# Layer with windowed and differential attention, gates, projections and norms

A Trainium2 kernel in raw Bass, and a series of changes to it. Each change is traced through the code, then its result is given.

`make_plan` builds one list of steps, and each engine's block walks it in order, emitting only its own part of each step; semaphores order the engines. The weights come as `NT` = 26 projection tiles and `KD` = 8 output tiles: sync loads tile n into slot n % 2 of `w_raw`, scalar rounds it to the high part, and a subtraction on another engine gives the low part. The tensor engine projects half tiles into PSUM, scalar writes them to `raw` (gate halves through a tanh), and rotary halves are swapped by DMA into `swp` and combined with `cos` and `sin`. 48 windows of scores, softmax, transposes and value products are interleaved with these projections. Gating, the output projection and a final norm close the kernel.

## The inputs

The reference program's inputs, by name, type and shape:

~~~text
x: float32 [1, 1024, 1024]
norm_w: float32 [1, 1024]
w_in: float32 [1, 1024, 3328]
sinks: float32 [1, 8]
lambda_q1: float32 [1, 64]
lambda_k1: float32 [1, 64]
lambda_q2: float32 [1, 64]
lambda_k2: float32 [1, 64]
subln_w: float32 [1, 128]
w_o: float32 [1, 1024, 1024]
final_norm_w: float32 [1024]
~~~

## The kernel

This version passes the check below. Parts that the changes do not touch are left out, as marked.

~~~python
from contextlib import ExitStack
import numpy as np
import concourse.bass as bass
from concourse import mybir
F32 = mybir.dt.float32
F32R = mybir.dt.float32r
ALU = mybir.AluOpType
ACT = mybir.ActivationFunctionType
AX_X = mybir.AxisListType.X
P = 128
S = 1024
D = 1024
HD = 64
KD = D // P
NS = S // P
HALF = 512
NEG = -1e30
CHUNK = 64
NB = 4
SCALE = HD ** -0.5
LAMBDA_INIT = 0.8 - 0.6
NORM_EPS = 1e-6
SUBLN_EPS = 1e-5
QA, KA, VA, GA, QB, KB, VB, GB = 0, 512, 640, 768, 1280, 1792, 2304, 2816
def weight_tiles():
    tiles = [("kb", 0), ("qb", 0), ("vb", 0)]
    for h, beside in zip(range(1, NB), (("va", 0), ("gb", 0), ("gb", 1))):
        tiles += [("kb", h), ("vb", h), ("qb", h), beside]
    tiles += [("qa", t) for t in range(4)] + [("ka", 0), ("gb", 2), ("gb", 3)] + [("ga", t) for t in range(4)]
    return tiles
TILES = weight_tiles()
NT = len(TILES)
STACKED = ("qb", "kb")
PROLOGUE = 4
WA = NB * NS
COLUMNS = {"qa": QA, "ka": KA, "va": VA, "ga": GA, "qb": QB, "kb": KB, "vb": VB, "gb": GB}
def make_plan():
    plan, waiting = [], []
    def project(half, a=0, b=3 * KD):
        plan.append(("proj", half, a, b))
    def after(half):
        plan.append(("copy", half))
        if half[1] == 1 and half[0] + 2 < NT:
            plan.append(("split", half[0] + 2))
        settle()
        waiting.append(half)
    def settle():
        for half in waiting:
            plan.append(("place", half))
            if TILES[half[0]][0] in STACKED:
                plan.append(("stack", half))
        waiting.clear()
    plan += [("xsquare", s) for s in range(3)] + [("xnorm", 0), ("split", 0)]
    for s in range(NS):
        plan += [("xsquare", s + 3)] if s + 3 < NS else []
        plan += [("xnorm", s + 1)] if s + 1 < NS else []
        plan += [("xturn", s)]
        plan += [("split", 1)] if s == 2 else []
        if s >= 3:
            half, a = [((0, 0), 0), ((0, 0), 12), ((1, 0), 0), ((1, 0), 12), ((0, 1), 0)][s - 3]
            project(half, a, 12 + a if s < NS - 1 else 24)
            if s != 3 and s != 5:
                after(half)
    plan += [("lambda",)]
    for half in ((1, 1), (2, 0), (2, 1)):
        project(half)
        after(half)
        if half == (2, 0):
            plan += [("scores", 0, 0), ("scores", 0, 1)]
    plan += [("softmax", 0)]
    fills = []
    for h in range(1, NB):
        n = 3 + 4 * (h - 1)
        fills += [[x] for x in ((n, 0), (n, 1), (n + 1, 0), (n + 1, 1), (n + 2, 0), (n + 3, 0), (n + 2, 1), (n + 3, 1))]
    n = 3 + 4 * (NB - 1)
    fills += [[(n + t, 0), (n + t, 1)] for t in range(4)]
    fills += [[(t, h)] for t in range(n + 4, NT) for h in range(2)]
    steps = WA + 2 * NS
    fills += [[] for _ in range(steps - len(fills))]
    windowed_gates = 0
    for w in range(steps):
        fill = fills[w]
        if fill:
            project(fill[0], 0, 12 if len(fill) == 1 else 24)
        if w + 1 < steps:
            plan += [("scores", w + 1, m) for m in range(2) if w + 1 < WA or m == (w + 1) % 2]
        if len(fill) == 2:
            after(fill[0])
        plan += [("turns", w)]
        if fill:
            project(fill[-1], 12 if len(fill) == 1 else 0, 24)
        if w + 1 < steps:
            plan += [("softmax", w + 1)]
        if fill:
            after(fill[-1])
        else:
            settle()
        plan += [("values", w)]
        if not fill and w >= WA:
            done = sum(st[0] == "split" for st in plan)
            plan += [("split", n) for n in range(done, min(done + 2, NT + KD))]
            ready = (w - WA + 1) // 2
            plan += [("gate", i) for i in range(windowed_gates, min(windowed_gates + 2, ready))]
            windowed_gates = min(windowed_gates + 2, ready)
    settle()
    plan += [("gate", i) for i in range(windowed_gates, NS)]
    done = sum(st[0] == "split" for st in plan)
    plan += [("split", n) for n in range(done, NT + KD)]
    plan += [("msplit", 0), ("msplit", 1)]
    for i in range(NS):
        plan += [("out", i), ("result", i)]
        plan += [("msplit", i + 2)] if i + 2 < NS else []
    return plan
PLAN = make_plan()
def build(nc, x, norm_w, w_in, sinks, lq1, lk1, lq2, lk2, subln_w, w_o, final_w, cos_t, sin_t, out):
    x_rows = x.rearrange("b (i p) d -> p (b i) d", p=P)
    out_rows = out.rearrange("b (i p) d -> p (b i) d", p=P)
    w_cols = w_in.rearrange("l (k p) c -> p (l k) c", p=P)
    with ExitStack() as ctx:
        def keep(name, shape, dt=F32):
            return ctx.enter_context(nc.sbuf_tensor(name, shape, dt))
        ident = keep("ident", [P, P])
        w_raw = keep("w_raw", [P, 2, KD, P])
        w_hi = keep("w_hi", [P, 2, KD, P], F32R)
        w_lo = keep("w_lo", [P, 2, KD, P], F32R)
        o_b = keep("o_b", [P, NB, NS, P])
        raw = keep("raw", [P, 2, HALF])
        swp = keep("swp", [P, 2, HALF])
        o_sq = keep("o_sq", [P, 4, P])
# ... lines 130 to 145 left out
        with ExitStack() as early:
            def first(name, shape, dt=F32):
                return early.enter_context(nc.sbuf_tensor(name, shape, dt))
# ... lines 149 to 155 left out
            aT = first("aT", [P, 2, HALF])
            cos = first("cos", [P, S])
            sin = first("sin", [P, S])
            xT_hi = first("xT_hi", [P, KD, S], F32R)
            xT_lo = first("xT_lo", [P, KD, S], F32R)
        with ExitStack() as tail:
            def last_of(name, shape, dt=F32):
                return tail.enter_context(nc.sbuf_tensor(name, shape, dt))
# ... lines 164 to 180 left out
        def psum(name, shape):
            return ctx.enter_context(nc.psum_tensor(name, shape, F32))
# ... lines 183 to 187 left out
        def sem(name):
            return ctx.enter_context(nc.semaphore(name))
# ... lines 190 to 243 left out
        def count(n, kinds):
            return sum(k in kinds for k in kind_of[:n])
        ROTARY, VALUE, GATE = ("qa", "ka", "qb", "kb"), ("va", "vb"), ("ga", "gb")
        def bank_no(n):
            return n % 4 if n < PROLOGUE or n > n_attention else 4
        def bank(n):
            b = bank_no(n)
            return pP[:, :] if b == 4 else pS[:, b // 2, (b % 2) * HALF:(b % 2 + 1) * HALF]
# ... lines 252 to 266 left out
        def turns_of(w):
            return [t for t in att_turns if t[1] == w]
        def turns_read(n, kinds):
            return sum(t[0] in kinds for t in turns[:n + 1])
        def wait_bank_free(pe, n):
            earlier = [j for j in range(n) if bank_no(j) == bank_no(n)]
            if earlier:
                pe.wait_ge(copy_ok, earlier[-1] + 1)
                if kind_of[earlier[-1]] in GATE:
                    pe.wait_ge(gate_ok, count(earlier[-1] + 1, GATE))
            if n > n_attention:
                pe.wait_ge(exp_ok[bank_no(n) // 2], WA + NS)
        def wait_stage_free(eng, n):
# ... lines 280 to 289 left out
            else:
                eng.wait_ge(rope_ok, count(n - 1, ROTARY))
        def swaps(n):
            return 64 * sum(kind_of[j] in ROTARY for j in range(n % 2, n + 1, 2))
        def stacked(n):
            return 16 * sum({"kb": 4, "qb": 8}.get(kind_of[j], 0) for j in range(n % 2, n + 1, 2))
        def tile_done(kind, j, half=1):
            return number[(TILES.index((kind, j)), half)] + 1
        def o_visit(w):
            return w // 4 if w < WA else NS + w - WA
        def visit(w):
            return w if w < WA else WA + (w - WA) // 2
        def o_stat(stat, v):
            return stat[:, 2 + v // 2, 4 * (v % 2):4 * (v % 2) + 4]
        def columns_a(i):
            return (P, P) if i == 0 else (CHUNK, P + CHUNK)
        block = ctx.enter_context(nc.Block())
        @block.sync
        def _(sp):
            def load_w(n):
                if n >= NT + KD:
                    return
                if n >= 2:
                    sp.wait_ge(w_hi_ok, n - 1)
                    sp.wait_ge(w_lo_ok, n - 1)
                b = n % 2
                if n >= NT:
                    e = n - NT
                    dst = w_raw[:, b].rearrange("p k c -> p (k c)")
                    for g in range(2):
                        r = g * 4 * HD + e * HD if e < 4 else e * P + g * HD
                        sp.dma_start(dst[g * HD:(g + 1) * HD], w_o[0, r:r + HD, :]).then_inc(w_in_s[b], 16)
                    return
                kind, j = TILES[n]
                for g in range(2):
                    if kind in ("qa", "ga"):
                        c = COLUMNS[kind] + g * 4 * HD + j * HD
                        sp.dma_start(w_raw[:, b, :, g * HD:(g + 1) * HD], w_cols[:, :, c:c + HD]).then_inc(w_in_s[b], 16)
                    else:
                        c = COLUMNS[kind] + j * P
                        k = slice(g * KD // 2, (g + 1) * KD // 2)
                        sp.dma_start(w_raw[:, b, k, :], w_cols[:, k, c:c + P]).then_inc(w_in_s[b], 16)
            sp.dma_start(x_in[:, 0, :], x_rows[:, 0, :]).then_inc(x_in_s[0], 16)
            sp.dma_start(norm_row, norm_w[0:1, :].broadcast_to([P, D])).then_inc(norm_in, 16)
            for b in range(1, 4):
                sp.dma_start(x_in[:, b, :], x_rows[:, b, :]).then_inc(x_in_s[b], 16)
            load_w(0)
            load_w(1)
            for dst, src in ((lam_in[:, 0], lq1[0:1, :].broadcast_to([P, HD])),
                             (lam_in[:, 1], lk1[0:1, :].broadcast_to([P, HD])),
                             (lam_in[:, 2], lq2[0:1, :].broadcast_to([P, HD])),
                             (lam_in[:, 3], lk2[0:1, :].broadcast_to([P, HD])),
                             (sub_w[:], subln_w.rearrange("l e -> e l")),
                             (sink[:], sinks[0:1, :].broadcast_to([P, 8]))):
                sp.dma_start(dst, src).then_inc(const_in, 16)
            sp.dma_start(cos[:], cos_t).then_inc(table_in, 16)
            sp.dma_start(sin[:], sin_t).then_inc(table_in, 16)
            for st in PLAN:
                if st[0] == "xturn" and st[1] + 4 < NS:
                    s = st[1] + 4
                    sp.wait_ge(turn_ok, 2 * st[1] + 2)
                    sp.dma_start(x_in[:, s % 4, :], x_rows[:, s, :]).then_inc(x_in_s[s % 4], 16)
                if st[0] == "split":
                    load_w(st[1] + 2)
                if st[0] == "copy" and TILES[st[1][0]][0] in ROTARY:
                    n = number[st[1]]
                    sp.wait_ge(copy_ok, n + 1)
                    for q in range(4):
                        to, fr = 32 * q, 32 * (q ^ 1)
                        sp.dma_start(swp[to:to + 32, n % 2, :], raw[fr:fr + 32, n % 2, :]).then_inc(swap_s[n % 2], 16)
                if st[0] == "stack":
                    (t, half), n = st[1], number[st[1]]
                    kind, j = TILES[t]
                    frames = slice(half * HALF, (half + 1) * HALF)
                    low, high = slice(0, HD), slice(HD, P)
                    hi, lo = swp[:, n % 2, :], raw[:, n % 2, :]
                    sp.wait_ge(stack_lo, count(n + 1, STACKED))
                    if kind == "kb":
                        if j >= 2:
                            for m in range(2):
                                sp.wait_ge(scores_ok[m], NS * (j - 1))
                        k = kb[:, j % 2].bitcast(F32)
                        copies = [(k[low, 0, frames], hi[low]), (k[high, 0, frames], lo[low]),
                                  (k[low, 1, frames], lo[high]), (k[high, 1, frames], hi[high])]
                    else:
                        if j >= 1:
                            for m in range(2):
                                sp.wait_ge(scores_ok[m], NS * (j - 1) + 4 * (half + 1))
                        q = qb[:].bitcast(F32)
                        copies = [(q[low, 0, 0, frames], hi[low]), (q[low, 1, 0, frames], lo[low]),
                                  (q[high, 0, 0, frames], lo[low]), (q[high, 1, 0, frames], hi[low]),
                                  (q[low, 0, 1, frames], lo[high]), (q[low, 1, 1, frames], hi[high]),
                                  (q[high, 0, 1, frames], hi[high]), (q[high, 1, 1, frames], lo[high])]
                    for dst, src in copies:
                        sp.dma_start(dst, src).then_inc(stack_s[n % 2], 16)
                if st == ("msplit", 0):
                    sp.wait_ge(rope_ok, count(len(projs), ROTARY))
                    sp.dma_start(fin_w[:], final_w.rearrange("(o d) -> o d", o=1).broadcast_to([P, D])).then_inc(fin_in, 16)
                    sp.wait_ge(av_ok, len(att_turns))
                    for b in range(2):
                        sp.dma_start(x_again[:, b, :], x_rows[:, b, :]).then_inc(x_again_s[b], 16)
# ... lines 391 to 399 left out
        def _(pe):
            def turn(t, blocks):
                n = turn_no[t]
                if n >= 2 and turns[n - 2][0] in ("x", "o"):
                    pe.wait_ge(turn_dve, turns_read(n - 2, ("x", "o")))
                elif n >= 2:
                    pe.wait_ge(turn_act, turns_read(n - 2, ("a", "v")))
                for k, src in enumerate(blocks):
                    tr = pe.transpose(pT[:, n % 2, k * P:(k + 1) * P], src, ident[:])
                tr.then_inc(turn_ok, 1)
            pe.wait_ge(const_ok, 1)
            for st in PLAN:
# ... lines 412 to 416 left out
                if st[0] == "proj":
                    (t, half), a, b = st[1:]
                    n = number[st[1]]
                    if a == 0:
                        if half == 0:
                            pe.wait_ge(w_hi_ok, t + 1)
                            pe.wait_ge(w_lo_ok, t + 1)
                        if t == 0:
                            pe.wait_ge(turn_dve, NS * (half + 1))
# ... lines 426 to 506 left out
                if st[0] == "out":
                    i = st[1]
                    b = i % 2
                    if i == 0:
                        for m in range(2):
                            pe.wait_ge(exp_ok[m], WA + NS)
                        pe.wait_ge(w_hi_ok, NT + KD)
                        pe.wait_ge(w_lo_ok, NT + KD)
                    if i >= 2:
                        pe.wait_ge(y_ok, i - 1)
# ... lines 517 to 525 left out
        def _(act):
            def copy(out_, in_, scale=1.0):
                return nc.scalar.activation(out_, in_, ACT.Copy, scale=scale)
            for st in PLAN:
# ... lines 530 to 546 left out
                if st[0] == "split":
                    n = st[1]
                    act.wait_ge(w_in_s[n % 2], 32 * (n // 2 + 1))
                    if n < NT:
                        if n >= 2:
                            act.wait_ge(proj_ok, number[(n - 2, 1)] + 1)
                        copy(w_hi[:, n % 2], w_raw[:, n % 2]).then_inc(w_hi_ok, 1)
                    else:
                        if n == NT:
                            act.wait_ge(proj_ok, len(projs))
                        copy(wo_hi[:, n - NT, :], w_raw[:, n % 2].rearrange("p k c -> p (k c)")).then_inc(w_hi_ok, 1)
                if st[0] == "copy":
                    n = number[st[1]]
                    act.wait_ge(proj_ok, n + 1)
                    wait_stage_free(act, n)
                    if kind_of[n] in GATE:
                        nc.scalar.activation(raw[:, n % 2, :], bank(n), ACT.Tanh, scale=0.5).then_inc(copy_ok, 1)
                    else:
                        copy(raw[:, n % 2, :], bank(n), SCALE if kind_of[n][0] == "q" else 1.0).then_inc(copy_ok, 1)
                if st[0] == "stack":
                    n = number[st[1]]
                    act.wait_ge(rope_ok, count(n + 1, ROTARY))
                    copy(swp[:, n % 2, :].bitcast(F32R), raw[:, n % 2, :]).then_inc(stack_hi, 1)
                if st[0] == "place" and TILES[st[1][0]][0] in VALUE:
                    n = turn_no[("v", st[1])]
# ... lines 572 to 621 left out
                if st[0] == "msplit":
                    i = st[1]
                    if i == 0:
                        act.wait_ge(av_ok, len(att_turns))
                        act.wait_ge(turn_dve, turns_read(len(turns) - 1, ("x", "o")))
                    act.wait_ge(mixa_ok, i + 1)
                    if i >= 2:
# ... lines 629 to 639 left out
        def _(dve):
            chain = [0]
            def link(ins):
                chain[0] += 1
                ins.then_inc(dve_chain, 1)
                dve.wait_ge(dve_chain, chain[0])
            for st in PLAN:
                if st[0] == "lambda":
                    dve.wait_ge(const_in, 16 * 6)
                    for j in range(2):
                        nc.vector.tensor_tensor_reduce(out=lam_junk[:, j], in0=lam_in[:, 2 * j], in1=lam_in[:, 2 * j + 1], scale=1.0,
                                                       scalar=0.0, op0=ALU.mult, op1=ALU.add,
                                                       accum_out=lam_s[:, j:j + 1]).then_inc(lam_dot, 1)
                    link(nc.vector.tensor_scalar(neg_sink[:], sink[:], -1.0, None, ALU.mult))
                    link(nc.vector.tensor_scalar(sub_ws[:], sub_w[:], (1.0 - LAMBDA_INIT) * 0.5, None, ALU.mult))
                    dve.wait_ge(lam_exp, 1)
                    link(nc.vector.tensor_tensor(lam_s[:, 4:5], lam_s[:, 2:3], lam_s[:, 3:4], ALU.subtract))
                    link(nc.vector.tensor_scalar(neg_lam[:], lam_s[:, 4:5], -1.0, -LAMBDA_INIT, ALU.mult, ALU.add))
                if st[0] == "xnorm":
                    s = st[1]
                    if s == 0:
                        dve.wait_ge(norm_in, 16)
                    dve.wait_ge(x_rstd, s + 1)
                    nc.vector.scalar_tensor_tensor(out=x_in[:, s % 4, :], in0=x_in[:, s % 4, :], scalar=rstd[:, 0, s:s + 1],
                                                   in1=norm_row, op0=ALU.mult, op1=ALU.mult).then_inc(x_norm, 1)
                if st[0] == "xturn":
                    s = st[1]
                    for r in range(2):
                        n = turn_no[("x", s, r)]
                        dve.wait_ge(xhi_ok, 2 * s + r + 1)
                        hi = xT_hi[:, 4 * r:4 * r + 4, s * P:(s + 1) * P]
                        nc.vector.tensor_tensor(xT_lo[:, 4 * r:4 * r + 4, s * P:(s + 1) * P],
                                                pT[:, n % 2, :].rearrange("p (k s) -> p k s", k=4),
                                                hi.bitcast(F32), ALU.subtract).then_inc(turn_dve, 1)
                if st[0] == "copy" and TILES[st[1][0]][0] in GATE:
                    n = number[st[1]]
                    dve.wait_ge(copy_ok, n + 1)
                    (t, half), j = st[1], TILES[st[1][0]][1]
                    if TILES[t][0] == "ga":
                        dve.wait_ge(av_ok, sum(x_[1] < WA for x_ in att_turns))
                        dst = gA[:, j, half * HALF:(half + 1) * HALF]
                    else:
                        dst = swp[:, n % 2, :]
                    nc.vector.scalar_tensor_tensor(out=dst, in0=raw[:, n % 2, :], scalar=1.0, in1=bank(n),
                                                   op0=ALU.add, op1=ALU.mult).then_inc(gate_ok, 1)
                if st[0] == "place":
                    (t, half), n = st[1], number[st[1]]
                    kind, j = TILES[t]
                    frames = slice(half * HALF, (half + 1) * HALF)
                    if kind in ROTARY:
                        dve.wait_ge(rope_mul, count(n + 1, ROTARY))
                        if kind in STACKED:
                            places = [(slice(0, P), raw[:, n % 2, :])]
                        elif kind == "qa":
                            places = [(slice(0, P), qa[:, j, frames])]
                        else:
                            half_rows = [slice(m * HD, (m + 1) * HD) for m in range(2)]
                            places = [(r, ka[r, m, frames]) for m, r in enumerate(half_rows)]
                            dve.wait_ge(ka_zero, 1)
                        for rows, dst in places:
                            sum_ = nc.vector.tensor_tensor(dst, raw[rows, n % 2, :], swp[rows, n % 2, :], ALU.add)
                        sum_.then_inc(rope_ok, 1)
                    if kind == "gb":
                        tn = turn_no[("o", st[1])]
                        dve.wait_ge(turn_ok, tn + 1)
                        dve.wait_ge(gate_ok, count(n + 1, GATE))
                        nc.vector.scalar_tensor_tensor(out=mixB[:, j, frames], in0=pT[:, tn % 2, :], scalar=sub_ws[:, 0:1],
                                                       in1=swp[:, n % 2, :], op0=ALU.mult,
                                                       op1=ALU.mult).then_inc(turn_dve, 1)
                if st[0] == "stack":
                    n = number[st[1]]
                    dve.wait_ge(stack_hi, count(n + 1, STACKED))
                    nc.vector.tensor_tensor(raw[:, n % 2, :].bitcast(F32R), raw[:, n % 2, :], swp[:, n % 2, :],
                                            ALU.subtract).then_inc(stack_lo, 1)
                if st[0] == "gate":
                    i = st[1]
                    dve.wait_ge(o_copied, NS + 2 * i + 2)
                    dve.wait_ge(gate_ok, count(len(projs), GATE))
                    rows = mixA[:, :, i * P:(i + 1) * P]
                    nc.vector.scalar_tensor_tensor(out=rows, in0=rows, scalar=0.5, in1=gA[:, :, i * P:(i + 1) * P],
                                                   op0=ALU.mult, op1=ALU.mult).then_inc(mixa_ok, 1)
                if st[0] == "softmax" and st[1] < WA:
                    w = st[1]
                    keys = (w % NS + 1) * P
                    for m in range(2):
                        dve.wait_ge(scores_ok[m], w + 1)
                        link(nc.vector.memset(pS[0:CHUNK, m, keys - CHUNK:keys], NEG))
                        nc.vector.tensor_reduce(nmax[:, m, 0:1], pS[:, m, 0:keys], AX_X, ALU.max,
                                                negate=True).then_inc(max_ok[m], 1)
                    for m in range(2):
                        dve.wait_ge(exp_ok[m], w + 1)
                    link(nc.vector.reciprocal(rinv[:, :, 0:1], rsum[:, :, 0:1]))
                    link(nc.vector.tensor_scalar(rinv[:, 1, 1:2], rinv[:, 1, 0:1], neg_lam[:, 0:1], None, ALU.mult))
                    link(nc.vector.tensor_scalar(pr[:, 1, 0:keys], pr[:, 1, 0:keys], rinv[:, 1, 1:2], None, ALU.mult))
                    if w >= 2:
                        dve.wait_ge(turn_ok, turn_no[turns_of(w - 2)[-1]] + 1)
                    nc.vector.scalar_tensor_tensor(out=at[:, w % 2, 0:keys], in0=pr[:, 0, 0:keys], scalar=rinv[:, 0, 0:1],
                                                   in1=pr[:, 1, 0:keys], op0=ALU.mult, op1=ALU.add).then_inc(at_ok, 1)
                if st[0] == "softmax" and st[1] >= WA:
                    w = st[1]
                    m, i = w % 2, (w - WA) // 2
                    c, nk = columns_a(i)
                    dve.wait_ge(scores_ok[m], visit(w) + 1)
                    link(nc.vector.memset(pS_a[0:CHUNK, m, :, 3 * CHUNK:4 * CHUNK], NEG))
                    if i > 0:
                        link(nc.vector.memset(pS_a[CHUNK:P, m, :, CHUNK:2 * CHUNK], NEG))
                    link(nc.vector.tensor_reduce(nmax[:, m, :], pS_a[:, m, :, c:c + nk], AX_X, ALU.max, negate=True))
                    link(nc.vector.tensor_tensor(nmax[:, m, :], nmax[:, m, :], neg_sink[:, 4 * m:4 * m + 4], ALU.min))
                    nc.vector.tensor_tensor(esink[:, 0, :], nmax[:, m, :], neg_sink[:, 4 * m:4 * m + 4],
                                            ALU.subtract).then_inc(max_ok[m], 1)
                    dve.wait_ge(exp_ok[m], visit(w) + 1)
                    dve.wait_ge(esink_ok, w - WA + 1)
                    link(nc.vector.tensor_tensor(rsum[:, m, :], rsum[:, m, :], esink[:, 1, :], ALU.add))
                    link(nc.vector.reciprocal(rinv[:, m, :], rsum[:, m, :]))
                    dve.wait_ge(turn_ok, turn_no[turns_of(w - 2)[-1]] + 1)
                    if w < WA + 2:
                        nc.vector.memset(at_a[:, m, :, 0:CHUNK], 0.0)
                    nc.vector.tensor_tensor(at_a[:, m, :, c:c + nk], pr_a[:, m, :, c:c + nk],
                                            rinv[:, m, :].unsqueeze(2).broadcast_to([P, 4, nk]), ALU.mult).then_inc(at_ok, 1)
                if st[0] == "values" and st[1] < WA and st[1] % 4 == 3:
                    v = o_visit(st[1])
                    dve.wait_ge(o_copied, v + 1)
                    nc.vector.tensor_reduce(o_stat(ss, v), o_sq[:], AX_X, ALU.add).then_inc(o_ss, 1)
                if st[0] == "values" and st[1] % 4 == 0 and 4 <= st[1] <= WA:
                    v = o_visit(st[1]) - 1 if st[1] < WA else NS - 1
                    dve.wait_ge(o_rstd, v + 1)
                    rows = o_b[:, v // 2, 4 * (v % 2):4 * (v % 2) + 4, :]
                    nc.vector.tensor_tensor(rows, rows, o_stat(rstd, v).unsqueeze(2).broadcast_to([P, 4, P]),
                                            ALU.mult).then_inc(o_norm, 1)
                if st[0] == "msplit":
                    i = st[1]
                    dve.wait_ge(mhi_ok, i + 1)
                    for g, mix in enumerate((mixA, mixB)):
                        lo = nc.vector.tensor_tensor(mix_lo[:, i % 2, 4 * g:4 * g + 4, :], mix[:, :, i * P:(i + 1) * P],
                                                     mix_hi[:, i % 2, 4 * g:4 * g + 4, :].bitcast(F32), ALU.subtract)
                    lo.then_inc(mlo_ok, 1)
                if st[0] == "result":
                    i = st[1]
                    b = i % 2
                    if i == 0:
                        dve.wait_ge(fin_in, 16)
                    dve.wait_ge(out_ok, i + 1)
                    dve.wait_ge(x_again_s[b], 16 * (i // 2 + 1))
                    nc.vector.tensor_tensor(y[:, b, :], pS[:, b, :], x_again[:, b, :], ALU.add).then_inc(y_ok, 1)
                    dve.wait_ge(y_rstd, i + 1)
                    nc.vector.scalar_tensor_tensor(out=res[:, b, :], in0=y[:, b, :], scalar=rstd[:, 1, i:i + 1],
                                                   in1=fin_w[:], op0=ALU.mult, op1=ALU.mult).then_inc(res_ok, 1)
        @block.gpsimd
        def _(pool):
            chain = [0]
            def link(ins):
                chain[0] += 1
                ins.then_inc(pool_chain, 1)
                pool.wait_ge(pool_chain, chain[0])
            def inverse_root(stat, sums, scale, eps, done):
                mean, root = stat
                link(nc.gpsimd.tensor_scalar(mean, sums, scale, eps, ALU.mult, ALU.add))
                nc.gpsimd.tensor_tensor(root, mean, minus_half[:, 0:root.shape[1]], ALU.pow).then_inc(done, 1)
            link(nc.gpsimd.memset(minus_half[:], -0.5))
            link(nc.gpsimd.memset(ident[:], 0.0))
            nc.gpsimd.affine_select(out=ident[:], in_=ident[:], compare_op=ALU.not_equal, fill=1.0, base=0,
                                    pattern=[[-1, P]], channel_multiplier=1).then_inc(const_ok, 1)
            for st in PLAN:
                if st[0] == "xnorm":
                    s = st[1]
                    pool.wait_ge(x_ss, s + 1)
                    inverse_root((ms[:, 0, s:s + 1], rstd[:, 0, s:s + 1]), ss[:, 0, s:s + 1], 1.0 / D, NORM_EPS, x_rstd)
                if st[0] == "split":
                    n = st[1]
                    pool.wait_ge(w_hi_ok, n + 1)
                    if n < NT:
                        nc.gpsimd.tensor_tensor(w_lo[:, n % 2], w_raw[:, n % 2], w_hi[:, n % 2].bitcast(F32),
                                                ALU.subtract).then_inc(w_lo_ok, 1)
                    else:
                        nc.gpsimd.tensor_tensor(wo_lo[:, n - NT, :], w_raw[:, n % 2].rearrange("p k c -> p (k c)"),
                                                wo_hi[:, n - NT, :].bitcast(F32), ALU.subtract).then_inc(w_lo_ok, 1)
                if st[0] == "copy" and TILES[st[1][0]][0] in ROTARY:
                    n = number[st[1]]
                    half = st[1][1]
                    frames = slice(half * HALF, (half + 1) * HALF)
                    if n == 0:
                        pool.wait_ge(table_in, 32)
                    pool.wait_ge(swap_s[n % 2], swaps(n))
                    nc.gpsimd.tensor_tensor(raw[:, n % 2, :], raw[:, n % 2, :], cos[:, frames], ALU.mult)
                    nc.gpsimd.tensor_tensor(swp[:, n % 2, :], swp[:, n % 2, :], sin[:, frames],
                                            ALU.mult).then_inc(rope_mul, 1)
                if st == ("values", 3 * NS - 1):
                    for m in range(2):
                        pool.wait_ge(scores_ok[m], 3 * NS)
                    nc.gpsimd.memset(ka[:], 0.0).then_inc(ka_zero, 1)
                if st[0] == "values" and st[1] < WA and st[1] % 4 == 3:
                    v = o_visit(st[1])
                    pool.wait_ge(o_ss, v + 1)
                    inverse_root((o_stat(ms, v), o_stat(rstd, v)), o_stat(ss, v), 1.0 / P, SUBLN_EPS, o_rstd)
                if st[0] == "result":
                    i = st[1]
                    pool.wait_ge(y_ss, i + 1)
                    inverse_root((ms[:, 1, i:i + 1], rstd[:, 1, i:i + 1]), ss[:, 1, i:i + 1], 1.0 / D, NORM_EPS, y_rstd)
def rotary_tables():
    inv_freq = (1.0 / (np.float32(10000.0) ** (np.arange(0, HD, 2, dtype=np.float32) / np.float32(HD)))).astype(np.float32)
    freqs = np.arange(S, dtype=np.float32)[None, :] * inv_freq[:, None]
    c, s = np.cos(freqs.astype(np.float64)), np.sin(freqs.astype(np.float64))
    return (np.concatenate([c, c] * 2).astype(np.float32), np.concatenate([-s, s] * 2).astype(np.float32))
_INS = ["x", "norm_w", "w_in", "sinks", "lambda_q1", "lambda_k1", "lambda_q2", "lambda_k2", "subln_w", "w_o",
        "final_norm_w"]
def kernel(**inputs):
# ... lines 846 to 850 left out
    for name, a in [(n, inputs[n]) for n in _INS] + [("cos", cos_t), ("sin", sin_t)]:
        arrays[f"in_{name}"] = np.ascontiguousarray(a)
        args.append(nc.dram_tensor(f"in_{name}", arrays[f"in_{name}"].shape, F32, kind="ExternalInput").ap())
    args.append(nc.dram_tensor("out", (1, S, D), F32, kind="ExternalOutput").ap())
# ... lines 855 to 858 left out
~~~

## The check

Each version is built for the chip and then run in the instruction-level simulator with its race detector on. The run must end, and the outputs must be finite and agree with the reference within bounds. A version can fail by a data race (a PSUM bank conflict among them), a semaphore race, a deadlock, NaN or inf, wrong values, a read of memory that it has not written, or a refusal by the build. The simulator fills memory that was never written with NaN and refuses most reads of bytes that still belong to an earlier tile.

## Change 1, to the kernel above

~~~diff
--- before.py
+++ after.py
@@ -35,13 +35,17 @@
 WA = NB * NS
 COLUMNS = {"qa": QA, "ka": KA, "va": VA, "ga": GA, "qb": QB, "kb": KB, "vb": VB, "gb": GB}
 def make_plan():
-    plan, waiting = [], []
+    plan, waiting, loads = [], [], []
     def project(half, a=0, b=3 * KD):
         plan.append(("proj", half, a, b))
     def after(half):
+        for n in loads:
+            plan.append(("load", n + 2))
+        loads.clear()
         plan.append(("copy", half))
         if half[1] == 1 and half[0] + 2 < NT:
             plan.append(("split", half[0] + 2))
+            loads.append(half[0] + 2)
         settle()
         waiting.append(half)
     def settle():
@@ -50,12 +54,12 @@
             if TILES[half[0]][0] in STACKED:
                 plan.append(("stack", half))
         waiting.clear()
-    plan += [("xsquare", s) for s in range(3)] + [("xnorm", 0), ("split", 0)]
+    plan += [("xsquare", s) for s in range(3)] + [("xnorm", 0)]
     for s in range(NS):
         plan += [("xsquare", s + 3)] if s + 3 < NS else []
         plan += [("xnorm", s + 1)] if s + 1 < NS else []
         plan += [("xturn", s)]
-        plan += [("split", 1)] if s == 2 else []
+        plan += [("split", s - 2)] if s in (2, 3) else [("load", s - 2)] if s in (4, 5) else []
         if s >= 3:
             half, a = [((0, 0), 0), ((0, 0), 12), ((1, 0), 0), ((1, 0), 12), ((0, 1), 0)][s - 3]
             project(half, a, 12 + a if s < NS - 1 else 24)
@@ -98,14 +102,15 @@
         plan += [("values", w)]
         if not fill and w >= WA:
             done = sum(st[0] == "split" for st in plan)
-            plan += [("split", n) for n in range(done, min(done + 2, NT + KD))]
+            for n in range(done, min(done + 2, NT + KD)):
+                plan += [("split", n), ("load", n + 2)]
             ready = (w - WA + 1) // 2
             plan += [("gate", i) for i in range(windowed_gates, min(windowed_gates + 2, ready))]
             windowed_gates = min(windowed_gates + 2, ready)
-    settle()
     plan += [("gate", i) for i in range(windowed_gates, NS)]
     done = sum(st[0] == "split" for st in plan)
-    plan += [("split", n) for n in range(done, NT + KD)]
+    for n in range(done, NT + KD):
+        plan += [("split", n), ("load", n + 2)]
     plan += [("msplit", 0), ("msplit", 1)]
     for i in range(NS):
         plan += [("out", i), ("result", i)]
@@ -349,8 +354,8 @@
                     s = st[1] + 4
                     sp.wait_ge(turn_ok, 2 * st[1] + 2)
                     sp.dma_start(x_in[:, s % 4, :], x_rows[:, s, :]).then_inc(x_in_s[s % 4], 16)
-                if st[0] == "split":
-                    load_w(st[1] + 2)
+                if st[0] == "load":
+                    load_w(st[1])
                 if st[0] == "copy" and TILES[st[1][0]][0] in ROTARY:
                     n = number[st[1]]
                     sp.wait_ge(copy_ok, n + 1)
~~~

The change adds a "load" plan step, so that sync issues `load_w` there rather than at "split", moves the first two splits after early "xturn" steps, and drops one `settle()`. Two things are to be checked: whether every tile from 2 to `NT + KD - 1` is loaded exactly once before its split, and whether sync's waits on `w_hi_ok` and `w_lo_ok` never block a DMA those semaphores depend on.

Sync calls `load_w` for tiles 0 and 1 before its PLAN loop and afterwards only at "load". The opening loop names tiles 2 and 3 at `s` 4 and 5. Each split n from 2 to 25 enters `loads`, and the next `after` call emits load n + 2, which gives 4 to 27. The window branch pairs splits 26 to 33 with loads 28 to 35, and 34 and 35 return at `if n >= NT + KD`. A load of this list follows split n - 2 and precedes split n, so each tile is loaded once and in time.

Load n waits for `w_hi_ok` and `w_lo_ok` at n - 1, the count that split n - 2 completes, and that split is an earlier step: split 0 at `s` 2 serves load 2 at `s` 4. Scalar's split n - 2 needs tile n - 2 and, from split 2 on, an earlier projection; gpsimd's needs scalar's copy. Swap and stack DMAs of the steps before it have already been issued by sync, so the wait holds back nothing it rests on. The dropped `settle()` stood after windows 42 to 47, whose empty fills call `settle()` themselves.

Verdict: it passes the check.

Result: the version passed the check.

## Change 2, on top of change 1

~~~diff
--- before.py
+++ after.py
@@ -84,21 +84,15 @@
     windowed_gates = 0
     for w in range(steps):
         fill = fills[w]
-        if fill:
-            project(fill[0], 0, 12 if len(fill) == 1 else 24)
+        for half in fill:
+            project(half)
+            after(half)
+        if not fill:
+            settle()
+        plan += [("turns", w)]
         if w + 1 < steps:
             plan += [("scores", w + 1, m) for m in range(2) if w + 1 < WA or m == (w + 1) % 2]
-        if len(fill) == 2:
-            after(fill[0])
-        plan += [("turns", w)]
-        if fill:
-            project(fill[-1], 12 if len(fill) == 1 else 0, 24)
-        if w + 1 < steps:
             plan += [("softmax", w + 1)]
-        if fill:
-            after(fill[-1])
-        else:
-            settle()
         plan += [("values", w)]
         if not fill and w >= WA:
             done = sum(st[0] == "split" for st in plan)
@@ -676,6 +670,15 @@
                         nc.vector.tensor_tensor(xT_lo[:, 4 * r:4 * r + 4, s * P:(s + 1) * P],
                                                 pT[:, n % 2, :].rearrange("p (k s) -> p k s", k=4),
                                                 hi.bitcast(F32), ALU.subtract).then_inc(turn_dve, 1)
+                if st[0] == "split":
+                    n = st[1]
+                    dve.wait_ge(w_hi_ok, n + 1)
+                    if n < NT:
+                        nc.vector.tensor_tensor(w_lo[:, n % 2], w_raw[:, n % 2], w_hi[:, n % 2].bitcast(F32),
+                                                ALU.subtract).then_inc(w_lo_ok, 1)
+                    else:
+                        nc.vector.tensor_tensor(wo_lo[:, n - NT, :], w_raw[:, n % 2].rearrange("p k c -> p (k c)"),
+                                                wo_hi[:, n - NT, :].bitcast(F32), ALU.subtract).then_inc(w_lo_ok, 1)
                 if st[0] == "copy" and TILES[st[1][0]][0] in GATE:
                     n = number[st[1]]
                     dve.wait_ge(copy_ok, n + 1)
@@ -692,6 +695,10 @@
                     kind, j = TILES[t]
                     frames = slice(half * HALF, (half + 1) * HALF)
                     if kind in ROTARY:
+                        if n == 0:
+                            dve.wait_ge(table_in, 32)
+                        dve.wait_ge(swap_s[n % 2], swaps(n))
+                        link(nc.vector.tensor_tensor(raw[:, n % 2, :], raw[:, n % 2, :], cos[:, frames], ALU.mult))
                         dve.wait_ge(rope_mul, count(n + 1, ROTARY))
                         if kind in STACKED:
                             places = [(slice(0, P), raw[:, n % 2, :])]
@@ -809,15 +816,6 @@
                     s = st[1]
                     pool.wait_ge(x_ss, s + 1)
                     inverse_root((ms[:, 0, s:s + 1], rstd[:, 0, s:s + 1]), ss[:, 0, s:s + 1], 1.0 / D, NORM_EPS, x_rstd)
-                if st[0] == "split":
-                    n = st[1]
-                    pool.wait_ge(w_hi_ok, n + 1)
-                    if n < NT:
-                        nc.gpsimd.tensor_tensor(w_lo[:, n % 2], w_raw[:, n % 2], w_hi[:, n % 2].bitcast(F32),
-                                                ALU.subtract).then_inc(w_lo_ok, 1)
-                    else:
-                        nc.gpsimd.tensor_tensor(wo_lo[:, n - NT, :], w_raw[:, n % 2].rearrange("p k c -> p (k c)"),
-                                                wo_hi[:, n - NT, :].bitcast(F32), ALU.subtract).then_inc(w_lo_ok, 1)
                 if st[0] == "copy" and TILES[st[1][0]][0] in ROTARY:
                     n = number[st[1]]
                     half = st[1][1]
@@ -825,7 +823,6 @@
                     if n == 0:
                         pool.wait_ge(table_in, 32)
                     pool.wait_ge(swap_s[n % 2], swaps(n))
-                    nc.gpsimd.tensor_tensor(raw[:, n % 2, :], raw[:, n % 2, :], cos[:, frames], ALU.mult)
                     nc.gpsimd.tensor_tensor(swp[:, n % 2, :], swp[:, n % 2, :], sin[:, frames],
                                             ALU.mult).then_inc(rope_mul, 1)
                 if st == ("values", 3 * NS - 1):
~~~

The change places each window's projections before its turns and scores, and moves the `w_lo`/`wo_lo` subtraction and the `cos` multiply of `raw` from gpsimd to vector. Two things are to be checked: whether the new order of PLAN leaves every engine's waits satisfiable, and whether vector's write of `raw` is ordered after the swap DMAs' reads and before the `ALU.add` with `swp`.

Window w now emits its projections and `after` calls, then "turns" w, "scores" and "softmax" w + 1, and "values" w, so scores 0 to w precede its `after` calls. A tight wait is sync's at the "stack" of a `qb` half: `sp.wait_ge(scores_ok[m], NS * (j - 1) + 4 * (half + 1))`. Head j's halves are stacked in windows 8(j - 1) + 5 and 8(j - 1) + 7, with 8(j - 1) + 6 and 8(j - 1) + 8 scores ahead, against 8(j - 1) + 4 and 8(j - 1) + 8 asked. A `kb` half asks 8(j - 1) with at least 8(j - 1) + 2 ahead. `after(half)` directly follows `project(half)`, so `wait_bank_free` finds the earlier copy ahead of it. "softmax" w + 1 asks for the turns of w - 1. Sync's `w_lo_ok` wait rests on vector's earlier split.

The four swap DMAs read `raw` and add 64 to `swap_s[n % 2]`; vector waits for the full `swaps(n)` before multiplying by `cos`. `link` then waits for that product, `rope_mul` covers gpsimd's `swp` product, and only then does the `ALU.add` issue.

Verdict: it passes the check.

Result: the version passed the check.

## Change 3, on top of change 1

~~~diff
--- before.py
+++ after.py
@@ -39,9 +39,6 @@
     def project(half, a=0, b=3 * KD):
         plan.append(("proj", half, a, b))
     def after(half):
-        for n in loads:
-            plan.append(("load", n + 2))
-        loads.clear()
         plan.append(("copy", half))
         if half[1] == 1 and half[0] + 2 < NT:
             plan.append(("split", half[0] + 2))
~~~

The change deletes from `after` the loop that turns entries of `loads` into "load" steps, together with the `loads.clear()` that follows it. Two things are to be checked: whether each tile from 4 on still has a "load" step ahead of its split, and whether `w_in_s[n % 2]` reaches the count scalar waits for before it copies `w_raw` into `w_hi`.

After the deletion three places can still emit "load" steps: the opening loop, with tiles 2 and 3, and the window branch and the final loop, with n + 2 for splits from 26 on. `loads.append(half[0] + 2)` still fills the list, but nothing reads it. Tiles 4 to 27 therefore have no "load" step, while their splits remain.

Each load gives its semaphore 2 x 16 = 32. Splits 2 and 3 ask for 64 and get it, from tiles 0 and 2 and from tiles 1 and 3. Split 4, emitted in `after((2, 1))`, makes scalar wait for 32 * (4 // 2 + 1) = 96 on `w_in_s[0]`, which stands at 64.

The next even load is tile 28, in the late windows. Sync meets the "copy" of half (3, 0) long before it, a rotary `kb` half, and waits on `copy_ok` for a copy that scalar emits only after split 4. Load 28 would also ask for `w_hi_ok` at 27. Scalar waits for a load by sync, sync for a copy by scalar, and both stay there: a deadlock.

Verdict: it deadlocks.

Result: the version deadlocked.

~~~text
DeadlockException: Deadlock detected!
simulate(): machine quiescent with 25 timeline(s) still parked — deadlock:
  core 0 I-134: parked on SemWait { wait: SyncWait { sync_type: semaphore, id: 122, ant_name: Some("copy_ok"), wait_mode: sem_ge_imm, wait_value: Some(7), wait_reg: None }, receive_overhead_ns: 0 }
  core 0 I-3486: parked on SemWait { wait: SyncWait { sync_type: semaphore, id: 117, ant_name: Some("w_in0"), wait_mode: sem_ge_imm, wait_value: Some(96), wait_reg: None }, receive_overhead_ns: 4 }
  core 0 I-4462: parked on SemWait { wait: SyncWait { sync_type: semaphore, id: 137, ant_name: Some("exp_ok0"), wait_mode: sem_ge_imm, wait_value: Some(1), wait_reg: None }, receive_overhead_ns: 11 }
[cut]
~~~

## Change 4, on top of change 2

~~~diff
--- before.py
+++ after.py
@@ -59,7 +59,7 @@
         plan += [("xsquare", s + 3)] if s + 3 < NS else []
         plan += [("xnorm", s + 1)] if s + 1 < NS else []
         plan += [("xturn", s)]
-        plan += [("split", s - 2)] if s in (2, 3) else [("load", s - 2)] if s in (4, 5) else []
+        plan += [("split", 1)] if s == 2 else []
         if s >= 3:
             half, a = [((0, 0), 0), ((0, 0), 12), ((1, 0), 0), ((1, 0), 12), ((0, 1), 0)][s - 3]
             project(half, a, 12 + a if s < NS - 1 else 24)
~~~

The change replaces the opening loop's splits at `s` 2 and 3 and loads at `s` 4 and 5 with a single `("split", 1)` at `s == 2`. Two things are to be checked: whether PLAN still holds a split for tile 0 and loads for tiles 2 and 3, and whether the counts of `w_hi_ok` and `w_lo_ok` match the tile numbers their waiters assume.

The list ahead of the loop is `[("xsquare", s) for s in range(3)] + [("xnorm", 0)]`, without a split, and `after` emits splits from 2 up and loads from 4 up. The new line itself adds split 1 alone. PLAN has no split 0 and no load of tiles 2 or 3.

Every split raises `w_hi_ok` by one, so scalar's copy at split 1 takes it from 0 to 1. Vector at that step runs `dve.wait_ge(w_hi_ok, n + 1)`, which asks for 2, and stops without raising `w_lo_ok`.

The next increment belongs to split 2 in `after((0, 1))`. Scalar reaches it only past the "xturn" of `s` 4, whose transposes stand behind the projection of (0, 0) on the tensor engine, and past the "copy" of half (0, 0), which waits on `proj_ok` for that projection. The tensor engine's projection of (0, 0) waits on `w_lo_ok` for 1, which only vector's split can give. Vector waits for scalar, scalar for the tensor engine, the tensor engine for vector: a deadlock.

The absent loads are a second fault, leaving `w_in_s[0]` at 32 where split 2 asks for 64. Split 2 lies behind this circle, so vector's wait comes first.

Verdict: it deadlocks.

Result: the version deadlocked.

~~~text
DeadlockException: Deadlock detected!
simulate(): machine quiescent with 40 timeline(s) still parked — deadlock:
  core 0 I-3528: parked on SemWait { wait: SyncWait { sync_type: semaphore, id: 113, ant_name: Some("turn_ok"), wait_mode: sem_ge_imm, wait_value: Some(9), wait_reg: None }, receive_overhead_ns: 8 }
  core 0 I-3530: parked on DeviceAcquire { device: Engine { engine: Activation, component: WAIT_STAGE }, role: OTHER, parts: DeviceParts { mask: 65535, mode: 0 } }
  core 0 I-3532: parked on DeviceAcquire { device: Engine { engine: Activation, component: WAIT_STAGE }, role: OTHER, parts: DeviceParts { mask: 65535, mode: 0 } }
  core 0 I-3534: parked on DeviceAcquire { device: Engine { engine: Activation, component: WAIT_STAGE }, role: OTHER, parts: DeviceParts { mask: 65535, mode: 0 } }
[cut]
~~~

## Change 5, on top of change 2

~~~diff
--- before.py
+++ after.py
@@ -695,10 +695,6 @@
                     kind, j = TILES[t]
                     frames = slice(half * HALF, (half + 1) * HALF)
                     if kind in ROTARY:
-                        if n == 0:
-                            dve.wait_ge(table_in, 32)
-                        dve.wait_ge(swap_s[n % 2], swaps(n))
-                        link(nc.vector.tensor_tensor(raw[:, n % 2, :], raw[:, n % 2, :], cos[:, frames], ALU.mult))
                         dve.wait_ge(rope_mul, count(n + 1, ROTARY))
                         if kind in STACKED:
                             places = [(slice(0, P), raw[:, n % 2, :])]
~~~

The change removes from vector's rotary "place" step the waits on `table_in` and `swap_s` and the multiply of `raw` by `cos`. Two things are to be checked: whether `rope_mul` alone orders vector's accesses to `raw` and `swp` after the swap DMAs, and whether `raw` holds its product with `cos` when it is added to `swp`.

At "copy" gpsimd waits for `table_in` when `n == 0` and for `swap_s[n % 2]` at `swaps(n)`, the full 64 per rotary half. Only then does it multiply `swp` by `sin` and raise `rope_mul`. Vector at "place" waits for `rope_mul` at `count(n + 1, ROTARY)`. By that count the swap DMAs have read `raw` and filled `swp`, and the `sin` product is finished, so vector's accesses are ordered.

`raw` of a rotary half is written by scalar's copy out of PSUM. The version it starts from kept the multiply by `cos` in vector's "place" step alone, since gpsimd there handles only `swp`. With that line gone no printed instruction reads `cos`, and the `ALU.add` forms `raw` plus `swp` times `sin`.

The factor on `raw` is then 1 in every frame. `inv_freq[0]` is 1, so row 0 at frame 3 should be scaled by cos(3) = -0.990, and its term enters with the opposite sign. All `qb`, `kb`, `qa` and `ka` halves are affected, 13 tiles, so scores and softmax weights of both attentions differ, and the output is finite but wrong.

Verdict: it gives wrong values.

Result: the version gave wrong values.

~~~text
output 0 (1, 1024, 1024): relative error 1.349e+00 (under 2e-2 is asked for); farthest at (0, 320, 152): 27.76626968383789 for -30.380857467651367
~~~
